# A change to a kernel

A Trainium2 kernel in raw Bass. Each change is traced through the code before it is run; then its result is given, and at the end why.

## The inputs

From the reference program:

~~~python
D_MODEL = 1024
BATCH = 1
SEQ = 512
DEPTH = 1
CHUNK = 64
Q_BLOCK = 128
MLA_HEADS = 8
MLA_NOPE = 64
MLA_ROPE = 32
MLA_QK = MLA_NOPE + MLA_ROPE
MLA_V = 64
Q_LORA = 256
KV_LORA = 128
ROPE_BASE = 10000.0
CA_HEADS = 8
CA_HEAD_DIM = 64
LEFT_CHUNKS = 8
BAND = (LEFT_CHUNKS + 1) * CHUNK
MAX_REL = 256
MLA_WIDTH = MLA_HEADS * MLA_V
CA_WIDTH = CA_HEADS * CA_HEAD_DIM
IN_WIDTHS = (Q_LORA, KV_LORA, MLA_ROPE, CA_WIDTH, CA_WIDTH, CA_WIDTH, D_MODEL, D_MODEL)
IN_WIDTH = Q_LORA + KV_LORA + MLA_ROPE + 3 * CA_WIDTH + 2 * D_MODEL
N_GROUPS = 4
EXPERTS_PER_GROUP = 8
N_EXPERTS = N_GROUPS * EXPERTS_PER_GROUP
TOP_K = 2
EXPERT_FF = 256
NORM_EPS = 1e-6
NEG_INF = -1e30
N_MOD = 6
D_MIX = 2 * D_MODEL
D_ATT = D_MIX // 2
ATT_HEAD_DIM = 64
ATT_HEADS = D_ATT // ATT_HEAD_DIM
ATT_STEPS = 128
DILATIONS = (1, 4, 16)
D_SSM = D_MIX - D_ATT
SSM_HEAD_DIM = 64
SSM_HEADS = D_SSM // SSM_HEAD_DIM
SSM_GROUPS = 2
SSM_STATE = 128
CONV_WIDTH = 4
CHUNK_2 = 128
NORM_EPS_2 = 1e-5
def setup_inputs(seed=0):
    out = dict(first_inputs(seed))
    for name, value in second_inputs(seed + 1).items():
        if name != "x":
            out[name + "_2"] = value
    return out
def setup_inputs(seed=0):
    import zlib
    import numpy as np
    out = dict(_drawn_inputs(seed))
    spreads = {}
    factors = {'g_mix': 3.245,
     'g_q': 8.0,
     'g_kv': 3.425,
     'b_re': 11.138,
     'conv_b_2': 3.549,
     'ln_b_2': 2.675,
     'b_rg': 5.2,
     'g_ffn': 2.872}
    for name, (base, spread) in spreads.items():
        noise = np.random.default_rng([zlib.crc32(name.encode()), seed]).standard_normal(out[name].shape)
        drawn = base * np.exp(spread * noise) if base else spread * noise
        out[name] = __import__('jax').numpy.asarray(drawn.astype(out[name].dtype))
    for name, factor in factors.items():
        out[name] = (out[name] * factor).astype(out[name].dtype)
    return out
~~~

## The kernel

This version passes the check below. Parts that the changes do not touch are left out, as marked.

~~~python
from contextlib import ExitStack
import numpy as np
import concourse.bass as bass
from concourse import mybir
F32 = mybir.dt.float32
I32 = mybir.dt.int32
ALU = mybir.AluOpType
ACT = mybir.ActivationFunctionType
AX_X = mybir.AxisListType.X
P = 128
T = 512
TT = T // P
D = 1024
KT = D // P
RING = 12
HG = 8
# ... lines 17 to 34 stand in the diff
V_AT, _n = {}, 0
for _name, _k in V_NAMES:
    V_AT[_name] = _n
# ... lines 38 to 45 left out
def build(nc, xT_d, vec_d, rows_d, pos_d, rel_d, wr_d, wdt_d, pre_d, moe_d, post_d, out_d):
    ctx = ExitStack()
    with ctx:
        def sb(name, shape, dt=F32):
            return ctx.enter_context(nc.sbuf_tensor(name, shape, dt))
        def sem(name):
            return ctx.enter_context(nc.semaphore(name))
        ring = sb("ring", [P, RING, D])
        RA = sb("RA", [P, KT, T])
        RB = sb("RB", [P, KT, T])
        RC = sb("RC", [P, KT, T])
        RD = sb("RD", [P, KT, T])
        RE = sb("RE", [P, KT, T])
        RF = sb("RF", [P, KT, T])
        RG = sb("RG", [P, KT, T])
        RH = sb("RH", [P, KT, T])
        SB = sb("SB", [P, 2, T])
        PB = sb("PB", [P, 2, T])
        PTB = sb("PTB", [P, 2, T])
        OTK = sb("OTK", [P, 2, T])
        SQ = sb("SQ", [P, 2, T])
        RINV = sb("RINV", [P, T])
        MASK = sb("MASK", [P, T])
        ident = sb("ident", [P, P])
        ones = sb("ones", [P, P])
        upper = sb("upper", [P, P])
        flip = sb("flip", [P, P])
        vec = sb("vec", [P, NV])
        rows = sb("rows", [P, NR])
        small = sb("small", [P, 256])
# ... lines 76 to 82 stand in the diff
        mod = small[:, 8:56]
        A1 = small[:, 56:64]
        A2 = small[:, 64:72]
# ... lines 86 to 90 left out
        cnt = small[:, 114:118]
# ... lines 92 to 104 left out
        REf = RE[:, :, :].rearrange("p a b -> p (a b)")
        RFf = RF[:, :, :].rearrange("p a b -> p (a b)")
        RDf = RD[:, :, :].rearrange("p a b -> p (a b)")
# ... lines 108 to 122 stand in the diff
        xgd = REf[:, 2048:3072].rearrange("p (h c) -> p h c", h=SSM_H)
        y_off = REf[:, 3072:4096].rearrange("p (h c) -> p h c", h=SSM_H)
        convbuf = [REf[:, 0:T + 3], REf[:, 1024:1024 + T + 3]]
        b_tok = RFf[:, 2048:3072].rearrange("p (g t n) -> p g t n", g=2, t=TT)
        state = RFf[:, 3072:4096].rearrange("p (g x) -> p g x", g=2)
        dt_t, cs_t, tot_t, adt_t, sd_t, dte_t, dec_t, tmp_t = (
            MASK[:, i * 64:(i + 1) * 64].rearrange("p (t h) -> p t h", t=TT) for i in range(8))
        cbm = OTK[:, 0, 0:256].rearrange("p (g l) -> p g l", g=2)
        delta, lnm = RH[:, 0, :], RH[:, 1, :]
        v2 = REf.rearrange("p (t d) -> p t d", t=TT)
        w_in = [sem(f"w_in{n}") for n in range(RING)]
# ... lines 134 to 139 stand in the diff
        wdt_in = sem("wdt_in")
        rev_in = sem("rev_in")
        ext_out = sem("ext_out")
# ... lines 143 to 164 left out
        g_done = sem("g_done")
        x1_ok = sem("x1_ok")
        lg_full = sem("lg_full")
# ... lines 168 to 174 stand in the diff
        st_t = sem("st_t")
        x_ev = sem("x_ev")
        sg_done = sem("sg_done")
        hid_done = sem("hid_done")
        z_ev = sem("z_ev")
        st_ev = sem("st_ev")
        y_full = sem("y_full")
        y_ev = sem("y_ev")
# ... lines 183 to 219 left out
        state_ok = sem("state_ok")
        y_tok = sem("y_tok")
        zt_ok = sem("zt_ok")
# ... lines 223 to 228 stand in the diff
        skip_ok = sem("skip_ok")
        cen_ok = sem("cen_ok")
        mu_full = sem("mu_full")
# ... lines 232 to 236 left out
        def slot(n):
            return ring[:, n % RING, :]
        def freed_pre(n):
            if n < 16:
                return ada_done, n + 1
            if n < 64:
                i, r = (n - 16) // 3, (n - 16) % 3
                return (acc, PE_S1 + i + 1) if r == 0 else (ada_done, 16 + 2 * i + r)
            if n < 67:
                return acc, PE_U + (4, 8, 16)[n - 64]
            if n < 91:
                return g_used, n - 66
            return acc, PE_O + n - 90
# ... lines 250 to 261 left out
        PE_XBC = PE_OT2 + 8
# ... lines 263 to 293 left out
        def _(sp):
            sp.dma_start(vec[:, :], vec_d).then_inc(c_in, 16)
            sp.dma_start(rows[:, :], rows_d.partition_broadcast(P)).then_inc(c_in, 16)
            for n in range(N_PRE):
# ... lines 298 to 327 stand in the diff
            for k in range(KT):
                sp.wait_ge(fin_ok, k + 1)
                sp.dma_start(out_d[k * P:(k + 1) * P, :], RC[:, k, :]).then_inc(out_done, 16)
            sp.wait_ge(out_done, 16 * KT)
        @block.tensor
        def _(pe):
            mm = nc.tensor.matmul
# ... lines 335 to 340 left out
            def arrive(n):
                pe.wait_ge(w_in[n % RING], 16 * (n // RING + 1))
            def arrive2(n):
                s = (N_PRE + n) % RING
                pe.wait_ge(w_in2[s], 16 * (n // RING + 1))
# ... lines 346 to 358 left out
            def stats(at, n, b):
                for k in range(n):
                    pe.wait_ge(sq_ready, at + k + 1)
# ... lines 362 to 371 left out
            def attend(g):
                ql, kr, vv, _ = group_ops(g)
                def scores(u):
# ... lines 375 to 379 left out
                    mm(ps[n % 2][:, 0:w], ql(h, t), kr(h, w), start=True, stop=True).then_inc(s_full, 1)
# ... lines 381 to 456 left out
            for h in range(HG):
                if h >= 2:
                    pe.wait_ge(flip_ev, h)
                mm(ps[4 + h % 2][:, :], flip[:, :], RG[:, h, :], start=True, stop=True).then_inc(flip_full, 1)
# ... lines 461 to 468 left out
            for i in range(KT):
# ... lines 470 to 480 left out
                for s, src in ((2, oaT), (3, obT)):
                    for k in range(4):
                        kk = (s - 2) * 4 + k
# ... lines 484 to 499 left out
            for i in range(KT):
                e = PE_H + i
                free_bank(e)
                t, hf = i // 2, i % 2
                for c in range(4):
                    last = nc.tensor.transpose(bank(e)[:, c * P:(c + 1) * P], hT(hf * 4 + c)[:, t * P:(t + 1) * P],
                                               ident[:, :])
                last.then_inc(acc, 1)
            pe.wait_ge(mask_ok, 1)
            for t in range(TT):
                for s in range(t + 1):
# ... lines 511 to 591 stand in the diff
            xT = lambda k: RA[:, k, :]
            for i in range(24):
                e = PE_Q2 + i
                arrive2(i)
                (column if i < 16 else column_tok)(e, slot(N_PRE + i), xT)
# ... lines 597 to 610 left out
            for i in range(8):
                e = PE_XT + i
                free_bank(e)
                t, hf = i // 2, i % 2
# ... lines 615 to 668 left out
            for i in range(8):
                e = PE_YT + i
                t, hf = i // 2, i % 2
# ... lines 672 to 701 left out
        def quad(ap):
            return ap.rearrange("p (a b) -> p a b", a=4)
# ... lines 704 to 736 left out
        def _(act):
            A = nc.scalar.activation
            links = [0]
            def link(ins):
                links[0] += 1
                ins.then_inc(act_c, 1)
                act.wait_ge(act_c, links[0])
            def evict(e, what):
                pairs, scale = what
                act.wait_ge(acc, e + 1)
                for dst, src in pairs:
                    ins = A(dst, src, ACT.Copy, scale=scale)
                ins.then_inc(ev[e % 2], 1)
            def norm(idx, at, n, b, src, ready, eps):
# ... lines 751 to 759 left out
                A(RINV[:, :], RINV[:, :], ACT.Exp, scale=-0.5).then_inc(rinv_ok, 1)
            def attend(g):
                def evict_pt(u):
# ... lines 763 to 769 left out
                    A(PTB[:, 1, 0:w], ps[3][:, 0:w], ACT.Copy).then_inc(pt_ready[1], 1)
# ... lines 771 to 790 left out
            act.dma_start(RA[:, 0:4, :], xT_d[0:T, :].rearrange("(k p) t -> p k t", p=P)).then_inc(x_in, 16)
            act.dma_start(RA[:, 4:8, :], xT_d[T:D, :].rearrange("(k p) t -> p k t", p=P)).then_inc(x_in, 16)
            act.dma_start(OTK[:, 0, :].bitcast(I32), pos_d.partition_broadcast(P)).then_inc(pos_in, 16)
# ... lines 794 to 800 left out
            A(cact, V("c", 0, 8), ACT.Silu).then_inc(cact_ok, 1)
# ... lines 802 to 804 left out
            act.dma_start(RG[:, :, :], bass.AP(ext_d.tensor, 0, [[1, P], [640, HG], [1, T]])).then_inc(bias_in, 16)
            act.wait_ge(ang_ok, 2)
            A(sinT, RH[:, 4, :], ACT.Sin)
            A(cosT, RH[:, 5, :], ACT.Sin).then_inc(rope_ok, 1)
# ... lines 809 to 824 left out
            for i in range(KT):
# ... lines 826 to 831 left out
                A(PB[:, i % 2, :], ps[b + 1][:, :], ACT.Tanh, scale=0.5).then_inc(g_tanh, 1)
            norm(3, ST_H2, KT, 2, lambda k: RA[:, k, :], lambda k: act.wait_ge(x1_ok, k + 1), eps1)
            for i in range(8):
                if i % 2:
                    e = PE_H + i
# ... lines 837 to 877 stand in the diff
                if i % 2:
                    evict(PE_Q2 + i, q2_dst(i))
# ... lines 880 to 882 left out
            for i in range(13):
                if i < 12:
# ... lines 885 to 887 left out
                    ins = A(convbuf[i % 2][:, 3:T + 3], bank(PE_XBC + i)[:, :], ACT.Copy)
                    ins.then_inc(ev[i % 2], 1)
                if i >= 1:
                    act.wait_ge(conv_ok, i)
                    tile = RG[:, i - 1, :] if i - 1 < 8 else RF[:, i - 9, :]
                    A(tile, tile, ACT.Silu).then_inc(xbc_ok, 1)
# ... lines 894 to 896 left out
            A(tmp_t[:, :, :], tmp_t[:, :, :], ACT.Ln, bias=ones[:, 0:1]).then_inc(sp2, 1)
# ... lines 898 to 905 left out
            A(dte_t[:, :, :], tmp_t[:, :, :], ACT.Exp).then_inc(sp2, 1)
            for c in range(TT):
                for q in range(4):
                    act.wait_ge(dd_ok, 4 * c + q + 1)
                    A(decay[:, 4 * q:4 * q + 4, :], decay[:, 4 * q:4 * q + 4, :], ACT.Exp).then_inc(ee_ok, 1)
# ... lines 911 to 914 left out
            for i in range(16):
# ... lines 916 to 919 left out
                A(zbuf(i), bank(e)[:, :], ACT.Silu).then_inc(ev[e % 2], 1)
# ... lines 921 to 924 left out
        def _(dve):
            v = nc.vector
            links = [0]
            def link(ins):
                links[0] += 1
                ins.then_inc(dve_c, 1)
                dve.wait_ge(dve_c, links[0])
            def evict(e, what):
                pairs, scale = what
                dve.wait_ge(acc, e + 1)
                for dst, src in pairs:
                    ins = v.tensor_scalar(dst, src, scale, None, ALU.mult) if scale != 1.0 else v.tensor_copy(dst, src)
                ins.then_inc(ev[e % 2], 1)
# ... lines 938 to 1003 left out
            for k in range(KT):
                ins = v.scalar_tensor_tensor(RB[:, k, :], RA[:, k, :], A1[:, k:k + 1], RINV[:, :], ALU.mult, ALU.mult)
# ... lines 1006 to 1035 left out
            for h in range(8):
                r = 64 if h % 2 == 0 else 32
                ins = v.tensor_tensor(RE[r:r + 32, h, :], SB[0:32, 0, :], SB[0:32, 1, :], ALU.add)
            link(ins)
            for c in range(16):
                if c % 2 == 0:
                    evict(PE_U + c, u_dst(c))
                if c in (6, 8):
# ... lines 1044 to 1048 left out
                    for h in range(4):
                        hh, o = 4 * r + h, 64 if h % 2 == 0 else 32
                        ins = v.tensor_tensor(RD[o:o + 32, hh, :], SB[32 * h:32 * h + 32, 0, :],
# ... lines 1052 to 1056 left out
            dve.sem_inc(lat_ok, 1)
# ... lines 1058 to 1066 left out
            for i in range(KT):
# ... lines 1068 to 1072 left out
                dve.sem_inc(ev[e % 2], 1)
# ... lines 1074 to 1079 left out
            dve.sem_inc(rinv_used, 1)
# ... lines 1081 to 1107 left out
            for t in range(TT):
                ins = v.tensor_tensor(el[:, t, :].rearrange("p (g e) -> p g e", g=4),
# ... lines 1110 to 1112 left out
            oh1, oh2 = r3(128, 32), OTK[:, 1, 256:384].rearrange("p (t n) -> p t n", t=TT)
# ... lines 1114 to 1118 left out
            v.tensor_tensor(lane(16, 4), top2, top1, ALU.subtract).then_inc(sp1, 1)
            link(v.tensor_tensor(chosen, oh1, oh2, ALU.add))
            dve.sem_inc(mask_ok, 1)
# ... lines 1122 to 1127 left out
            link(v.tensor_tensor(w2, w1, lane(48, 4), ALU.mult))
            link(v.tensor_tensor(oh1, oh1, w1.unsqueeze(2).to_broadcast([P, TT, 32]), ALU.mult))
            link(v.tensor_tensor(oh2, oh2, w2.unsqueeze(2).to_broadcast([P, TT, 32]), ALU.mult))
# ... lines 1131 to 1173 stand in the diff
                dve.wait_ge(y_ev, KT + 2 + q * KT)
            for k in range(KT):
                v.scalar_tensor_tensor(RA[:, k, :], RD[:, k, :], mod[:, 40 + k:41 + k], RA[:, k, :], ALU.mult,
# ... lines 1177 to 1183 left out
            dve.sem_inc(rinv_used, 1)
# ... lines 1185 to 1202 left out
            dve.sem_inc(lnm_ok, 1)
# ... lines 1204 to 1211 left out
            for i in range(12):
# ... lines 1213 to 1216 left out
                for w in range(1, 4):
                    ins = v.scalar_tensor_tensor(tile, buf[:, w:w + T], V("conv_w", 4 * i + w), tile, ALU.mult, ALU.add)
                    if w < 3:
                        link(ins)
                ins.then_inc(conv_ok, 1)
# ... lines 1222 to 1226 left out
            dve.sem_inc(sp1, 1)
# ... lines 1228 to 1231 left out
            dve.sem_inc(adt_ok, 1)
# ... lines 1233 to 1241 left out
            dve.sem_inc(cs_ok, 1)
# ... lines 1243 to 1247 left out
            for c in range(TT):
# ... lines 1249 to 1255 left out
                for q in range(4):
                    dve.wait_ge(csb_full, 4 * c + q + 1)
                    for h in range(4):
                        ins = v.tensor_scalar(decay[:, 4 * q + h, :], ps[2 + q % 2][:, h * P:(h + 1) * P],
                                              cs_t[:, c, 4 * q + h:4 * q + h + 1], 0.0, ALU.subtract, ALU.min)
                    ins.then_inc(dd_ok, 1)
                dve.wait_ge(skip_ok, c + 1)
                dve.wait_ge(yd_full, c + 1)
                for g in range(2):
                    yt = y_tokT[:, c, 8 * g:8 * g + 8, :]
                    ins = v.tensor_tensor(yt, yt, h8(ps[4 + g][:, :]), ALU.add)
                link(ins)
                if c > 0:
                    dve.wait_ge(yo_full, c)
                    for g in range(2):
                        ins = v.tensor_tensor(y_off[:, 8 * g:8 * g + 8, :], h8(ps[g][:, :]),
# ... lines 1272 to 1274 left out
                dve.sem_inc(y_tok, 1)
                if c < TT - 1:
                    dve.wait_ge(st_full, c + 1)
                    for g in range(2):
                        sv = h8(state[:, g, :])
                        if c == 0:
                            ins = v.tensor_copy(sv, h8(ps[6 + g][:, :]))
                        else:
                            link(v.tensor_tensor(sv, sv, heads(dec_t[:, c, :], 8 * g), ALU.mult))
                            ins = v.tensor_tensor(sv, sv, h8(ps[6 + g][:, :]), ALU.add)
                    link(ins)
                    dve.sem_inc(state_ok, 1)
# ... lines 1287 to 1290 left out
            for idx, reg, g in ((6, RB, "att_g"), (7, RG, "ssm_g")):
# ... lines 1292 to 1296 left out
                dve.sem_inc(rinv_used, 1)
            for i in range(KT):
# ... lines 1299 to 1303 left out
                dve.sem_inc(ev[e % 2], 1)
# ... lines 1305 to 1314 left out
        def _(pool):
            g = nc.gpsimd
            links = [0]
            def link(ins):
                links[0] += 1
                ins.then_inc(pool_c, 1)
                pool.wait_ge(pool_c, links[0])
# ... lines 1322 to 1325 left out
            link(g.affine_select(out=ident[:, :], in_=ident[:, :], compare_op=ALU.not_equal, fill=1.0, base=0,
                                 pattern=[[-1, P]], channel_multiplier=1))
            link(g.affine_select(out=upper[:, :], in_=ones[:, :], compare_op=ALU.is_ge, fill=0.0, base=0,
                                 pattern=[[1, P]], channel_multiplier=-1))
            g.memset(flip[:, :], 0.0).then_inc(flip_ev, 1)
            pool.wait_ge(flip_ev, 1)
            link(g.affine_select(out=flip[:, :], in_=flip[:, :], compare_op=ALU.not_equal, fill=1.0, base=1 - P,
# ... lines 1333 to 1338 stand in the diff
            g.memset(MASK[0:64, 448:512], NEG)
            g.memset(RD[96:128, 0:8:2, :], 0.0)
# ... lines 1341 to 1343 left out
            pool.sem_inc(zero_ok, 1)
# ... lines 1345 to 1351 left out
                g.tensor_scalar(RB[:, k, :], RB[:, k, :], mod[:, 24 + k:25 + k], None, ALU.add).then_inc(h_ok, 1)
            pool.wait_ge(pv_done, 2 * NU)
# ... lines 1354 to 1371 stand in the diff
            pool.wait_ge(lnm_ok, 1)
            for h in range(2 * HG):
                if h >= HG:
                    pool.wait_ge(biased, 2 * NU + 24 + h - HG + 1)
                link(g.tensor_scalar(RG[:, h % HG, :], delta, -float(2.0 ** (-8.0 * (h + 1) / 16)), None, ALU.mult))
                g.tensor_tensor(RG[:, h % HG, :], RG[:, h % HG, :], lnm, ALU.add).then_inc(bias_ok, 1)
            for t in range(TT):
# ... lines 1379 to 1381 left out
                g.tensor_tensor(xg_tok[:, t, :, :], xs_tok[:, t, :, :],
                                dt_t[:, t, :].unsqueeze(2).to_broadcast([P, SSM_H, SSM_P]), ALU.mult).then_inc(xg_ok, 1)
# ... lines 1384 to 1388 left out
            for c in range(TT):
# ... lines 1390 to 1396 left out
                for q in range(4):
                    pool.wait_ge(ee_ok, 4 * c + q + 1)
                    g.tensor_tensor(decay[:, 4 * q:4 * q + 4, :], decay[:, 4 * q:4 * q + 4, :],
                                    cbm[:, q // 2, :].unsqueeze(1).to_broadcast([P, 4, P]), ALU.mult).then_inc(mm_ok, 1)
# ... lines 1401 to 1412 left out
def kernel(**inputs):
# ... lines 1414 to 1416 left out
    w_in = a["w_in"][0]
# ... lines 1418 to 1435 left out
    first += [uq_t, ukv]
    for i in range(KT):
# ... lines 1438 to 1450 stand in the diff
    pair = np.stack([_tiles(out2[0:D]), _tiles(out2[D:2 * D])], 1).reshape(-1, P, D)
    post = np.concatenate([_tiles(w2[:, 0:3072]), _tiles(w2[:, 5120:6656]), _tiles(w2[:, 3072:5120]), pair], 0)
    w_rt = np.concatenate([a["w_rg"][0], a["w_re"][0]], 1).reshape(KT, P, 36).transpose(1, 0, 2)
    w_dt = w2[:, 6656:6672].reshape(KT, P, 16).transpose(1, 0, 2)
    inv = (10000.0 ** (-np.arange(16, dtype=np.float32) / np.float32(16))).astype(np.float32)
    parts = {"c": _cols(a["c"][0]), "b_ada": _cols(a["b_ada"][0]), "g_mix": _cols(a["g_mix"][0]),
# ... lines 1457 to 1461 left out
             "inv": np.tile(inv, 8)[:, None], "sign": np.tile(np.repeat(np.float32([-1, 1]), 16), 4)[:, None]}
# ... lines 1463 to 1477 left out
~~~

## The check

Each version is built for the chip and then run in the instruction-level simulator with its race detector on. The run must end, and the outputs must be finite and agree with the reference within bounds. A version can fail by a data race, a semaphore race, a deadlock, NaN or inf, wrong values, a read of memory that it has not written, or a refusal by the build. The simulator fills memory that was never written with NaN and refuses most reads of bytes that still belong to an earlier tile. The race detector takes semaphore waits and drains, with what follows from them, as order. Queue order serves between TensorE's matmuls and transposes, except in the row-tile case below; on another engine it does not order a compute instruction's write after an earlier compute instruction's read, whatever the distance. It also counts as data races, when nothing orders them, two engines on one PSUM bank and 32-partition quadrant, reads included; two matmuls from different row tiles of one tiling mode into one bank and quadrant; and two Pool instructions in which different Q7 cores both read or both write the same 16 partitions, the cores being counted from each operand's start partition. A wait on an engine's compute instruction covers its earlier compute instructions. Most reads of SBUF or PSUM bytes last written under another tensor's name are refused, padding included.

## Change 1, to the kernel above

~~~diff
--- before.py
+++ after.py
@@ -17,18 +17,14 @@
 EPS1, EPS2 = 1e-6, 1e-5
 NEG = -1e30
 MLA_SCALE = 96 ** -0.5
-N_EXP, QUAD, SLOTS = 32, 4, 64
+N_EXP, SLOTS = 32, 64
 MAXPASS = T // SLOTS
+MAX_QUADS = 12
 ALPHA = 2.0 ** 0.25
 SSM_H, SSM_P = 16, 64
 N_PRE = 16 + 48 + 3 + 24 + 8
-QUAD_TILES = 24
-N_QUADS = N_EXP // QUAD
+PAIR_TILES = 12
 N_POST = 8 * 3 + 12 + 8 + 8 + 16
-GU_AT = [0, 4, 10, 16]
-DN_AT = [8, 14, 20, 22]
-GU_END = [a + 4 for a in GU_AT]
-DN_END = [a + 2 for a in DN_AT]
 V_NAMES = [("c", 8), ("b_ada", 48), ("g_mix", 8), ("g_ffn", 8), ("g_final", 8), ("g_q", 2), ("g_kv", 1),
            ("conv_w", 48), ("conv_b", 12), ("att_g", 8), ("ssm_g", 8), ("ln_g", 8), ("ln_b", 8),
            ("inv", 1), ("sign", 1)]
@@ -76,7 +72,9 @@
         w_r = sb("w_r", [P, KT, 36])
         wdt = sb("wdt", [P, KT, 16])
         iota64 = sb("iota64", [P, SLOTS])
-        npi = sb("npi", [1, 1], I32)
+        nqi = sb("nqi", [1, 1], I32)
+        units = sb("units", [1, 2, SLOTS], I32)
+        sel = sb("sel", [P, 8])
         ps = [ctx.enter_context(nc.psum_tensor(f"ps{i}", [P, T], F32)) for i in range(8)]
         ext_d = nc.dram_tensor("ext_scratch", [HG, 640], F32, kind="Internal").ap()
         cact = small[:, 0:8]
@@ -108,15 +106,17 @@
         RHf = RH[:, :, :].rearrange("p a b -> p (a b)")
         RGf = RG[:, :, :].rearrange("p a b -> p (a b)")
         h2tok = RCf.rearrange("p (t d) -> p t d", t=TT)
-        posm = RFf[:, 0:1024 + 2 * TT]
-        combr = RFf[:, 1024:2048]
+        posm = RFf[:, 0:(MAXPASS * N_EXP + 1) * TT]
+        combr = RFf[:, 1040:1040 + N_EXP * TT]
         Zs = RFf[:, 2048:4096].rearrange("p (a d) -> p a d", a=2)
-        OH = REf[:, 0:512].rearrange("p (a t s) -> p a t s", a=2, t=TT)
-        OHW = REf[:, 512:1536].rearrange("p (a t s) -> p a t s", a=2, t=TT)
-        Xg = REf[:, 1536:2560].rearrange("p (a k s) -> p a k s", a=2, k=KT)
-        hid = REf[:, 2560:2816].rearrange("p (a f s) -> p a f s", a=2, f=2)
-        sg = REf[:, 2816:3072].rearrange("p (a x) -> p a x", a=2)
-        St = REf[:, 3072:4096].rearrange("p (a x) -> p a x", a=2)
+        OH = REf[:, 0:1024].rearrange("p (a t s) -> p a t s", a=2, t=TT)
+        OHW = REf[:, 1024:2048].rearrange("p (a t s) -> p a t s", a=2, t=TT)
+        St = REf[:, 2048:3072].rearrange("p (a x) -> p a x", a=2)
+        hid = REf[:, 3072:3584].rearrange("p (a f) -> p a f", a=2)
+        hidT = REf[:, 3584:4096].rearrange("p (a f s) -> p a f s", a=2, f=2)
+        Xg = RHf[:, 0:2048].rearrange("p (a k s) -> p a k s", a=2, k=KT)
+        sg = RHf[:, 2048:2560].rearrange("p (a x) -> p a x", a=2)
+        ranked = OTK[:, 1, 384:512].rearrange("p (a u) -> p a u", a=2)
         chosen = OTK[:, 0, 0:TT * N_EXP].rearrange("p (t e) -> p t e", t=TT)
         xs_tok, xg_tok, y_tokT = (r.rearrange("p (t h c) -> p t h c", t=TT, h=SSM_H) for r in (RCf, RHf, RDf))
         decay = REf[:, 0:2048].rearrange("p (h l) -> p h l", h=SSM_H)
@@ -134,6 +134,14 @@
         w_in2 = [sem(f"w_in2_{n}") for n in range(RING)]
         ada_done = sem("ada_done")
         moe_used = sem("moe_used")
+        dn_half = sem("dn_half")
+        ht_done = sem("ht_done")
+        ht_ev = sem("ht_ev")
+        cnt_full = sem("cnt_full")
+        flag_ok = sem("flag_ok")
+        rank_full = sem("rank_full")
+        rank_ok = sem("rank_ok")
+        list_full = sem("list_full")
         x_in = sem("x_in")
         c_in = sem("c_in")
         wr_in = sem("wr_in")
@@ -168,7 +176,7 @@
         mask_ok = sem("mask_ok")
         pos_full = sem("pos_full")
         route_ok = sem("route_ok")
-        np_ok = sem("np_ok")
+        list_ok = sem("list_ok")
         oh_ready = sem("oh_ready")
         ohw_ready = sem("ohw_ready")
         got = sem("got")
@@ -223,6 +231,7 @@
         mixn = sem("mixn")
         r_ok = sem("r_ok")
         mod_h = sem("mod_h")
+        sel_ok = sem("sel_ok")
         flip_full = sem("flip_full")
         flip_ev = sem("flip_ev")
         delta_ok = sem("delta_ok")
@@ -298,30 +307,23 @@
                 if n >= RING:
                     sp.wait_ge(*freed_pre(n - RING))
                 sp.dma_start(slot(n), pre_d[n]).then_inc(w_in[n % RING], 16)
-            for j in range(QUAD_TILES):
-                if j < RING:
-                    sp.wait_ge(*freed_pre(N_PRE + j - RING))
-                else:
-                    sp.wait_ge(moe_used, QUAD_TILES + j - RING + 1)
-                sp.dma_start(slot(N_PRE + j), moe_d[j]).then_inc(w_in[(N_PRE + j) % RING], 16)
-            with sp.Fori(1, N_QUADS) as q:
-                for j in range(QUAD_TILES):
-                    sp.wait_ge(moe_used, QUAD_TILES + j - RING + 1 + q * QUAD_TILES)
-                    sp.dma_start(slot(N_PRE + j), moe_d[bass.ds(q * QUAD_TILES + j, 1)].squeeze(0)).then_inc(
+            sp.wait_ge(list_ok, 1)
+            n_quads = sp.value_load(nqi[0:1, 0:1], min_val=1, max_val=MAX_QUADS)
+            at = [sp.value_load(units[0:1, 1, u:u + 1], min_val=0, max_val=N_EXP - 1) for u in range(2)]
+            for j in range(PAIR_TILES):
+                sp.wait_ge(*freed_pre(N_PRE + j - RING))
+                sp.dma_start(slot(N_PRE + j), moe_d[bass.ds(at[j % 2] * 6 + j // 2, 1)].squeeze(0)).then_inc(
+                    w_in[(N_PRE + j) % RING], 16)
+            with sp.Fori(1, n_quads * 2) as p:
+                at = [sp.value_load(units[0:1, 1, bass.ds(p * 2 + u, 1)], min_val=0, max_val=N_EXP - 1)
+                      for u in range(2)]
+                for j in range(PAIR_TILES):
+                    sp.wait_ge(moe_used, PAIR_TILES + 1 + j + p * PAIR_TILES)
+                    sp.dma_start(slot(N_PRE + j), moe_d[bass.ds(at[j % 2] * 6 + j // 2, 1)].squeeze(0)).then_inc(
                         w_in[(N_PRE + j) % RING], 16)
-            sp.wait_ge(np_ok, 1)
-            npass = sp.value_load(npi[0:1, 0:1], min_val=1, max_val=MAXPASS)
-            with sp.If(npass > 1):
-                with sp.Fori(1, npass) as p:
-                    with sp.Fori(0, N_QUADS) as q:
-                        for j in range(QUAD_TILES):
-                            sp.wait_ge(moe_used, QUAD_TILES + j - RING + 1 + q * QUAD_TILES
-                                       + p * (QUAD_TILES * N_QUADS))
-                            sp.dma_start(slot(N_PRE + j), moe_d[bass.ds(q * QUAD_TILES + j, 1)].squeeze(0)).then_inc(
-                                w_in[(N_PRE + j) % RING], 16)
             for n in range(N_POST):
                 if n < RING:
-                    sp.wait_ge(moe_used, QUAD_TILES + n - RING + 1 + npass * (QUAD_TILES * N_QUADS))
+                    sp.wait_ge(moe_used, PAIR_TILES + 1 + n + n_quads * (2 * PAIR_TILES))
                 else:
                     sp.wait_ge(*freed_post(n - RING))
                 sp.dma_start(slot(N_PRE + n), post_d[n]).then_inc(w_in2[(N_PRE + n) % RING], 16)
@@ -511,81 +513,103 @@
                     last = mm(ps[3][:, t * 32:t * 32 + 32], ones[:, :] if s < t else upper[:, :],
                               chosen[:, s, :], start=(s == 0), stop=(s == t))
             last.then_inc(pos_full, 1)
-            for s in range(TT):
-                last = mm(ps[4][:, 0:32], ones[:, :], chosen[:, s, :], start=(s == 0), stop=(s == TT - 1))
-            last.then_inc(pos_full, 1)
+            for r in range(4):
+                for s in range(TT):
+                    last = mm(ps[4][32 * r:32 * r + 32, 0:1], chosen[:, s, :], ones[:, 0:1], start=(s == 0),
+                              stop=(s == TT - 1))
+            last.then_inc(cnt_full, 1)
+            pe.wait_ge(flag_ok, 1)
+            mm(ps[5][:, 0:1], upper[:, :], sel[:, 6:7], start=True, stop=True)
+            mm(ps[5][:, 1:2], ones[:, :], sel[:, 6:7], start=True, stop=False)
+            mm(ps[5][:, 1:2], upper[:, :], sel[:, 7:8], start=False, stop=True)
+            mm(ps[5][:, 2:3], ones[:, :], sel[:, 6:7], start=True, stop=False)
+            mm(ps[5][:, 2:3], ones[:, :], sel[:, 7:8], start=False, stop=True).then_inc(rank_full, 1)
+            pe.wait_ge(rank_ok, 1)
+            for i in range(2):
+                for hf in range(2):
+                    last = mm(ps[5][0:1, 64 + i * SLOTS:64 + (i + 1) * SLOTS], sel[:, 2 * i + hf:2 * i + hf + 1],
+                              ranked[:, hf, :], start=(hf == 0), stop=(hf == 1))
+            last.then_inc(list_full, 1)
             pe.wait_ge(ev[0], PE_Q2 // 2)
             pe.wait_ge(ev[1], PE_Q2 // 2)
             pe.wait_ge(route_ok, 1)
-            pe.wait_ge(np_ok, 1)
-            npass = pe.value_load(npi[0:1, 0:1], min_val=1, max_val=MAXPASS)
+            pe.wait_ge(list_ok, 1)
+            n_quads = pe.value_load(nqi[0:1, 0:1], min_val=1, max_val=MAX_QUADS)
             pe.sem_inc(got, 2)
             pe.sem_inc(st_t, 2)
             pe.sem_inc(y_full, 1)
-            pe.sem_inc(moe_used, QUAD_TILES)
-            with pe.Fori(0, npass * N_QUADS) as q:
-                def warrive(j):
+            pe.sem_inc(ht_done, 2)
+            pe.sem_inc(moe_used, 2 * PAIR_TILES)
+            def gather(b, q2):
+                pe.wait_ge(oh_ready, b + 1 + q2)
+                pe.wait_ge(x_ev, b + 1 + q2)
+                for k in range(KT):
+                    for t in range(TT):
+                        last = mm(ps[k // 4][:, (k % 4) * P:(k % 4 + 1) * P], h2tok[:, t, k * P:(k + 1) * P],
+                                  OH[:, b % 2, t, :], start=(t == 0), stop=(t == TT - 1))
+                last.then_inc(got, 1)
+            gather(0, 0)
+            with pe.Fori(0, n_quads) as q:
+                def arrive_pair(b, j):
                     n = N_PRE + j
-                    pe.wait_ge(w_in[n % RING], 16 * (n // RING + 1) + q * (16 * QUAD_TILES // RING))
-                def gather(j):
-                    pe.wait_ge(oh_ready, j + 1 + q * QUAD)
-                    pe.wait_ge(x_ev, j + 1 + q * QUAD)
-                    for k in range(KT):
-                        for t in range(TT):
-                            last = mm(ps[j % 2][:, k * SLOTS:(k + 1) * SLOTS], h2tok[:, t, k * P:(k + 1) * P],
-                                      OH[:, j % 2, t, :], start=(t == 0), stop=(t == TT - 1))
-                    last.then_inc(got, 1)
-                def gate_up(j):
-                    pe.wait_ge(x_ev, j + 3 + q * QUAD)
-                    pe.wait_ge(hid_done, j + 1 + q * QUAD)
+                    pe.wait_ge(w_in[n % RING], 16 * (n // RING + 1 + b) + q * 32)
+                def gate_up(b):
+                    pe.wait_ge(x_ev, b + 2 + q * 2)
+                    pe.wait_ge(ht_ev, b + 1 + q * 2)
                     for s in range(4):
-                        warrive(GU_AT[j] + s)
-                        w = slot(N_PRE + GU_AT[j] + s)
-                        for k in range(KT):
-                            last = mm(ps[2 + j % 2][:, s * SLOTS:(s + 1) * SLOTS], w[:, k * P:(k + 1) * P],
-                                      Xg[:, j % 2, k, :], start=(k == 0), stop=(k == KT - 1))
-                        last.then_inc(moe_used, 1)
-                def down(j):
-                    pe.wait_ge(hid_done, j + 3 + q * QUAD)
-                    pr, o = j // 2, (j % 2) * SLOTS
-                    if j % 2 == 0:
-                        pe.wait_ge(z_ev, pr + 1 + q * 2)
-                    for s in range(2):
-                        warrive(DN_AT[j] + s)
+                        for u in range(2):
+                            arrive_pair(b, 2 * s + u)
+                        for k in range(2):
+                            kk = 2 * s + k
+                            for u in range(2):
+                                last = mm(ps[2 + b][u * SLOTS:(u + 1) * SLOTS, :],
+                                          Xg[:, b, kk, u * SLOTS:(u + 1) * SLOTS],
+                                          slot(N_PRE + 2 * s + u)[:, k * T:(k + 1) * T],
+                                          start=(kk == 0), stop=(kk == KT - 1))
+                        last.then_inc(moe_used, 2)
+                def down(b):
+                    pe.wait_ge(hid_done, b + 1 + q * 2)
+                    for f in range(2):
+                        last = nc.tensor.transpose(ps[2 + b][:, f * P:(f + 1) * P], hid[:, b, f * P:(f + 1) * P],
+                                                   ident[:, :])
+                    last.then_inc(ht_done, 1)
+                    pe.wait_ge(ht_ev, b + 3 + q * 2)
+                    for j in range(8, 12):
+                        arrive_pair(b, j)
                     for hf in range(2):
-                        for s in range(2):
-                            w = slot(N_PRE + DN_AT[j] + s)
-                            last = mm(ps[4 + hf][o:o + SLOTS, :], hid[:, j % 2, s, :], w[:, hf * T:(hf + 1) * T],
-                                      start=(s == 0), stop=(s == 1))
-                    last.then_inc(moe_used, 2)
-                def turn_slots(pr):
-                    pe.wait_ge(ohw_ready, 2 * pr + 2 + q * QUAD)
-                    pe.wait_ge(y_ev, pr + 1 + q * KT)
+                        pe.wait_ge(z_ev, 2 * b + hf + 1 + q * 4)
+                        for f in range(2):
+                            for u in range(2):
+                                last = mm(ps[4 + hf][u * SLOTS:(u + 1) * SLOTS, :],
+                                          hidT[:, b, f, u * SLOTS:(u + 1) * SLOTS],
+                                          slot(N_PRE + 8 + 2 * f + u)[:, hf * T:(hf + 1) * T],
+                                          start=(f == 0), stop=(f == 1))
+                        if hf == 0:
+                            last.then_inc(dn_half, 1)
+                    last.then_inc(moe_used, 4)
+                def turn_slots(b):
+                    pe.wait_ge(ohw_ready, b + 2 + q * 2)
+                    pe.wait_ge(y_ev, b + 1 + q * KT)
                     for t in range(TT):
-                        last = nc.tensor.transpose(ps[6 + pr][:, t * P:(t + 1) * P], OHW[:, pr, t, :], ident[:, :])
+                        last = nc.tensor.transpose(ps[6 + b][:, t * P:(t + 1) * P], OHW[:, b, t, :], ident[:, :])
                     last.then_inc(st_t, 1)
-                gather(0)
-                gather(1)
                 gate_up(0)
-                gather(2)
+                gather(1, q * 2)
+                down(0)
                 gate_up(1)
-                down(0)
-                gather(3)
-                gate_up(2)
+                turn_slots(0)
+                turn_slots(1)
+                gather(2, q * 2)
                 down(1)
-                turn_slots(0)
-                gate_up(3)
-                down(2)
-                turn_slots(1)
-                down(3)
-                pe.wait_ge(z_ev, 3 + q * 2)
                 pe.wait_ge(st_ev, 2 + q * 2)
                 for n in range(KT):
+                    if n % 4 == 0:
+                        pe.wait_ge(z_ev, 5 + n // 4 + q * 4)
                     if n >= 2:
                         pe.wait_ge(y_ev, n + 1 + q * KT)
-                    for pr in range(2):
-                        last = mm(ps[6 + n % 2][:, :], Zs[:, pr, n * P:(n + 1) * P], St[:, pr, :], start=(pr == 0),
-                                  stop=(pr == 1))
+                    for b in range(2):
+                        last = mm(ps[6 + n % 2][:, :], Zs[:, b, n * P:(n + 1) * P], St[:, b, :], start=(b == 0),
+                                  stop=(b == 1))
                     last.then_inc(y_full, 1)
             stats(ST_F, KT, 2)
             pe.wait_ge(x2_ok, KT)
@@ -837,41 +861,44 @@
                     evict(e, ([(tok_dst(h2tok, i // 2, 1), bank(e)[:, :])], 1.0))
             act.wait_ge(sp1, 1)
             A(SB[:, 0, 32:52], SB[:, 0, 0:20], ACT.Exp).then_inc(sp2, 1)
-            act.wait_ge(np_ok, 1)
-            npass = act.value_load(npi[0:1, 0:1], min_val=1, max_val=MAXPASS)
-            act.sem_inc(x_ev, 2)
-            act.sem_inc(z_ev, 1)
-            with act.Fori(0, npass * N_QUADS) as q:
-                def tiles(n):
-                    return QUAD_TILES + n + q * QUAD_TILES
-                def gathered(j):
-                    act.wait_ge(got, j + 3 + q * QUAD)
-                    act.wait_ge(moe_used, tiles(GU_END[j - 2] if j >= 2 else GU_END[j + 2] - QUAD_TILES))
-                    A(Xg[:, j % 2, :, :], ps[j % 2][:, :].rearrange("p (k s) -> p k s", k=KT), ACT.Copy).then_inc(x_ev, 1)
-                def gate(j):
-                    act.wait_ge(moe_used, tiles(GU_END[j]))
-                    act.wait_ge(hid_done, j + 1 + q * QUAD)
-                    A(sg[:, j % 2, :], ps[2 + j % 2][:, 0:2 * SLOTS], ACT.Silu).then_inc(sg_done, 1)
-                def downs(pr):
-                    act.wait_ge(moe_used, tiles(DN_END[2 * pr + 1]))
+            act.wait_ge(list_ok, 1)
+            n_quads = act.value_load(nqi[0:1, 0:1], min_val=1, max_val=MAX_QUADS)
+            act.sem_inc(x_ev, 1)
+            act.sem_inc(z_ev, 2)
+            act.sem_inc(ht_ev, 2)
+            def gathered(b, q2, q24):
+                act.wait_ge(got, b + 3 + q2)
+                act.wait_ge(moe_used, PAIR_TILES * b + 8 + q24)
+                A(Xg[:, b % 2, 0:4, :], quad(ps[0][:, :]), ACT.Copy)
+                A(Xg[:, b % 2, 4:8, :], quad(ps[1][:, :]), ACT.Copy).then_inc(x_ev, 1)
+            gathered(0, 0, 0)
+            with act.Fori(0, n_quads) as q:
+                def gate(b):
+                    act.wait_ge(moe_used, PAIR_TILES * (b + 2) + 8 + q * (2 * PAIR_TILES))
+                    A(sg[:, b, :], ps[2 + b][:, 0:256], ACT.Silu).then_inc(sg_done, 1)
+                def turned_hidden(b):
+                    act.wait_ge(ht_done, b + 3 + q * 2)
+                    act.wait_ge(moe_used, PAIR_TILES * b + 12 + q * (2 * PAIR_TILES))
+                    A(hidT[:, b, :, :], ps[2 + b][:, 0:256].rearrange("p (f s) -> p f s", f=2),
+                      ACT.Copy).then_inc(ht_ev, 1)
+                def downs(b):
                     act.wait_ge(y_full, 1 + q * KT)
-                    A(Zs[:, pr, 0:T], ps[4][:, :], ACT.Copy)
-                    A(Zs[:, pr, T:D], ps[5][:, :], ACT.Copy).then_inc(z_ev, 1)
-                def turned(pr):
-                    act.wait_ge(st_t, 3 + pr + q * 2)
-                    act.wait_ge(y_full, 1 + q * KT)
-                    A(St[:, pr, :], ps[6 + pr][:, :], ACT.Copy).then_inc(st_ev, 1)
-                gathered(0)
-                gathered(1)
+                    act.wait_ge(dn_half, b + 1 + q * 2)
+                    A(Zs[:, b, 0:T], ps[4][:, :], ACT.Copy).then_inc(z_ev, 1)
+                    act.wait_ge(moe_used, PAIR_TILES * (b + 3) + q * (2 * PAIR_TILES))
+                    A(Zs[:, b, T:D], ps[5][:, :], ACT.Copy).then_inc(z_ev, 1)
+                def turned(b):
+                    act.wait_ge(st_t, 3 + b + q * 2)
+                    A(St[:, b, :], ps[6 + b][:, :], ACT.Copy).then_inc(st_ev, 1)
                 gate(0)
-                gathered(2)
+                gathered(1, q * 2, q * (2 * PAIR_TILES))
+                turned_hidden(0)
+                downs(0)
                 gate(1)
-                gathered(3)
-                gate(2)
-                downs(0)
                 turned(0)
-                gate(3)
                 turned(1)
+                gathered(2, q * 2, q * (2 * PAIR_TILES))
+                turned_hidden(1)
                 downs(1)
             norm(4, ST_F, KT, 2, lambda k: RA[:, k, :], lambda k: act.wait_ge(x1_ok, KT + k + 1), eps1)
             for i in range(24):
@@ -1131,43 +1158,56 @@
             dve.wait_ge(pv_done, 2 * NU)
             def et(ap, p=0):
                 return ap[:, p * P:(p + 1) * P].rearrange("p (e t) -> p t e", t=TT)
-            for p in range(MAXPASS):
-                ins = v.tensor_tensor(et(combr, p), oh1, oh2, ALU.add)
-            link(ins)
-            dve.wait_ge(pos_full, 2)
+            link(v.tensor_tensor(et(combr), oh1, oh2, ALU.add))
+            dve.wait_ge(pos_full, 1)
             link(v.tensor_tensor(el, ps[3][:, 0:128].rearrange("p (t n) -> p t n", t=TT), chosen, ALU.mult))
             for p in range(MAXPASS):
                 ins = v.tensor_scalar(et(posm, p), el, -1.0 - p * SLOTS, None, ALU.add)
+            v.memset(posm[:, MAXPASS * P:(MAXPASS * N_EXP + 1) * TT], -1.0)
             link(ins)
             dve.sem_inc(route_ok, 1)
-            link(v.tensor_reduce(cnt[:, 0:1], ps[4][:, 0:32], AX_X, ALU.max))
-            link(v.tensor_scalar(cnt[:, 1:2], cnt[:, 0:1], 1.0 / SLOTS, (SLOTS - 1) / SLOTS - 0.5 + 1 / 128, ALU.mult,
-                                 ALU.add))
-            v.tensor_copy(npi[0:1, 0:1], cnt[0:1, 1:2]).then_inc(np_ok, 1)
-            dve.wait_ge(np_ok, 1)
-            npass = dve.value_load(npi[0:1, 0:1], min_val=1, max_val=MAXPASS)
+            dve.wait_ge(cnt_full, 1)
+            dve.wait_ge(sel_ok, 1)
+            link(v.tensor_scalar(sel[:, 6:8], sel[:, 4:6], ps[4][:, 0:1], None, ALU.is_lt))
+            dve.sem_inc(flag_ok, 1)
+            dve.wait_ge(rank_full, 1)
+            link(v.tensor_tensor(cnt[:, 0:2], ps[5][:, 0:2], sel[:, 6:8], ALU.mult))
+            link(v.tensor_scalar(cnt[:, 0:2], cnt[:, 0:2], 1.0, None, ALU.subtract))
+            for hf in range(2):
+                ins = v.tensor_scalar(ranked[:, hf, :], iota64[:, :], cnt[:, hf:hf + 1], None, ALU.is_equal)
+            link(ins)
+            link(v.tensor_scalar(cnt[:, 2:3], ps[5][:, 2:3], 0.25, 0.75 - 0.5 + 0.125, ALU.mult, ALU.add))
+            dve.sem_inc(rank_ok, 1)
+            link(v.tensor_copy(nqi[0:1, 0:1], cnt[0:1, 2:3]))
+            dve.wait_ge(list_full, 1)
+            link(v.tensor_scalar(units[0:1, 0, :], ps[5][0:1, 64:128], float(MAXPASS * N_EXP), None, ALU.add))
+            link(v.tensor_copy(units[0:1, 1, :], ps[5][0:1, 128:192]))
+            dve.sem_inc(list_ok, 1)
+            n_quads = dve.value_load(nqi[0:1, 0:1], min_val=1, max_val=MAX_QUADS)
             dve.wait_ge(y0_ok, 1)
-            dve.sem_inc(hid_done, 2)
             dve.sem_inc(y_ev, 2)
-            def one_hot(q, j):
-                dve.wait_ge(got, j + 1 + q * QUAD)
-                if j >= 2:
-                    dve.wait_ge(ohw_ready, j - 1 + q * QUAD)
-                at = bass.ds(q * (QUAD * TT) + j * TT, TT) if not isinstance(q, int) else slice(j * TT, (j + 1) * TT)
-                v.tensor_tensor(OH[:, j % 2, :, :], iota64[:, :].unsqueeze(1).to_broadcast([P, TT, SLOTS]),
-                                posm[:, at].unsqueeze(2).to_broadcast([P, TT, SLOTS]),
-                                ALU.is_equal).then_inc(oh_ready, 1)
+            def one_hot(b, q2):
+                dve.wait_ge(got, b + 1 + q2)
+                if b:
+                    dve.wait_ge(ohw_ready, b + q2)
+                for u in range(2):
+                    at = units[0:1, 0, bass.ds(q2 * 2 + 2 * b + u, 1)] if b else units[0:1, 0, u:u + 1]
+                    block_no = dve.value_load(at, min_val=0, max_val=MAXPASS * N_EXP)
+                    ins = v.tensor_tensor(OH[:, b % 2, :, u * SLOTS:(u + 1) * SLOTS],
+                                          iota64[:, :].unsqueeze(1).to_broadcast([P, TT, SLOTS]),
+                                          posm[:, bass.ds(block_no * TT, TT)].unsqueeze(2).to_broadcast([P, TT, SLOTS]),
+                                          ALU.is_equal)
+                ins.then_inc(oh_ready, 1)
             one_hot(0, 0)
-            one_hot(0, 1)
-            with dve.Fori(0, npass * N_QUADS) as q:
-                for j in range(QUAD):
-                    one_hot(q, j + 2)
-                    dve.wait_ge(sg_done, j + 1 + q * QUAD)
-                    dve.wait_ge(moe_used, QUAD_TILES + (DN_END[j - 2] if j >= 2 else DN_END[j + 2] - QUAD_TILES)
-                                + q * QUAD_TILES)
-                    v.tensor_tensor(hid[:, j % 2, :, :], sg[:, j % 2, :].rearrange("p (f s) -> p f s", f=2),
-                                    ps[2 + j % 2][:, 2 * SLOTS:4 * SLOTS].rearrange("p (f s) -> p f s", f=2),
-                                    ALU.mult).then_inc(hid_done, 1)
+            with dve.Fori(0, n_quads) as q:
+                def hidden(b):
+                    dve.wait_ge(sg_done, b + 1 + q * 2)
+                    dve.wait_ge(ht_done, b + 1 + q * 2)
+                    v.tensor_tensor(hid[:, b, :], sg[:, b, :], ps[2 + b][:, 256:512], ALU.mult).then_inc(hid_done, 1)
+                one_hot(1, q * 2)
+                hidden(0)
+                one_hot(2, q * 2)
+                hidden(1)
                 for n in range(KT):
                     dve.wait_ge(y_full, n + 2 + q * KT)
                     v.tensor_tensor(RD[:, n, :], RD[:, n, :], ps[6 + n % 2][:, :], ALU.add).then_inc(y_ev, 1)
@@ -1333,6 +1373,14 @@
                                  pattern=[[1, P]], channel_multiplier=1))
             pool.sem_inc(consts, 1)
             g.iota(iota64[:, :], [[1, SLOTS]], base=0, channel_multiplier=0, allow_small_or_imprecise_dtypes=True)
+            for hf in range(2):
+                link(g.iota(sel[:, hf:hf + 1], [[0, 1]], base=hf * P - MAXPASS * N_EXP, channel_multiplier=1,
+                            allow_small_or_imprecise_dtypes=True))
+                for r in range(4):
+                    link(g.iota(sel[32 * r:32 * r + 32, 2 + hf:3 + hf], [[0, 1]], base=0, channel_multiplier=1,
+                                allow_small_or_imprecise_dtypes=True))
+                    link(g.memset(sel[32 * r:32 * r + 32, 4 + hf:5 + hf], float((4 * hf + r) * SLOTS)))
+            pool.sem_inc(sel_ok, 1)
             pool.wait_ge(rev_in, 16)
             g.tensor_copy(ext_row[:, 0:255], ext_row[:, 255:256].to_broadcast([HG, 255])).then_inc(ext_ok, 1)
             link(g.memset(MASK[:, :], 0.0))
@@ -1354,18 +1402,20 @@
             link(g.memset(RD[:, :, :], 0.0))
             pool.sem_inc(y0_ok, 1)
             pool.wait_ge(route_ok, 1)
-            pool.wait_ge(np_ok, 1)
-            npass = pool.value_load(npi[0:1, 0:1], min_val=1, max_val=MAXPASS)
-            with pool.Fori(0, npass * N_QUADS) as q:
-                for j in range(QUAD):
-                    at = bass.ds(q * (QUAD * TT) + j * TT, TT)
-                    if j % 2 == 0:
-                        pool.wait_ge(st_t, j // 2 + 1 + q * 2)
-                    pool.wait_ge(oh_ready, j + 1 + q * QUAD)
-                    o = (j % 2) * SLOTS
-                    g.tensor_tensor(OHW[:, j // 2, :, o:o + SLOTS], OH[:, j % 2, :, :],
-                                    combr[:, at].unsqueeze(2).to_broadcast([P, TT, SLOTS]),
-                                    ALU.mult).then_inc(ohw_ready, 1)
+            pool.wait_ge(list_ok, 1)
+            n_quads = pool.value_load(nqi[0:1, 0:1], min_val=1, max_val=MAX_QUADS)
+            pool.sem_inc(ohw_ready, 1)
+            with pool.Fori(0, n_quads) as q:
+                for b in range(2):
+                    pool.wait_ge(st_t, b + 1 + q * 2)
+                    pool.wait_ge(oh_ready, b + 1 + q * 2)
+                    for u in range(2):
+                        e = pool.value_load(units[0:1, 1, bass.ds(q * 4 + 2 * b + u, 1)], min_val=0, max_val=N_EXP - 1)
+                        ins = g.tensor_tensor(OHW[:, b, :, u * SLOTS:(u + 1) * SLOTS],
+                                              OH[:, b, :, u * SLOTS:(u + 1) * SLOTS],
+                                              combr[:, bass.ds(e * TT, TT)].unsqueeze(2).to_broadcast([P, TT, SLOTS]),
+                                              ALU.mult)
+                    ins.then_inc(ohw_ready, 1)
             pool.wait_ge(x2_ok, KT)
             g.iota(delta, [[-1, T]], base=T - P, channel_multiplier=1, allow_small_or_imprecise_dtypes=True)
             g.iota(OTK[:, 0, :].bitcast(I32), [[-1, T]], base=2 * T - P, channel_multiplier=1).then_inc(delta_ok, 1)
@@ -1438,13 +1488,8 @@
         first += [ga[i:i + 1], gb[i:i + 1], oab[i:i + 1]]
     first += [_tiles(a["w_out"][0])]
     pre = np.concatenate(first, 0)
-    moe = np.empty((N_QUADS, QUAD_TILES, P, D), np.float32)
-    for j in range(QUAD):
-        gate = a["w_gate"][0][j::QUAD].reshape(N_QUADS, KT, P, 2, P).transpose(0, 3, 2, 1, 4).reshape(N_QUADS, 2, P, D)
-        up = a["w_up"][0][j::QUAD].reshape(N_QUADS, KT, P, 2, P).transpose(0, 3, 2, 1, 4).reshape(N_QUADS, 2, P, D)
-        moe[:, GU_AT[j]:GU_AT[j] + 2] = gate
-        moe[:, GU_AT[j] + 2:GU_AT[j] + 4] = up
-        moe[:, DN_AT[j]:DN_AT[j] + 2] = a["w_down"][0][j::QUAD].reshape(N_QUADS, 2, P, D)
+    gu = np.concatenate([a["w_gate"][0], a["w_up"][0]], 2).reshape(N_EXP, 4, 2, P, T).transpose(0, 1, 3, 2, 4)
+    moe = np.concatenate([gu.reshape(N_EXP, 4, P, D), a["w_down"][0].reshape(N_EXP, 2, P, D)], 1)
     moe = moe.reshape(-1, P, D)
     w2 = a["w_in_2"][0]
     out2 = a["w_out_2"][0]
~~~

### Trace

1. The hunks, in order.
 - Constants: `QUAD`, `QUAD_TILES` and the `GU_AT` tables go; `MAX_QUADS = 12` and `PAIR_TILES = 12` come.
 - Buffers: `nqi`, `units` [1,2,64] and `sel` [P,8] are new. Views change in RF (`posm`, `combr`), RE (OH, OHW, St, hid, hidT), RH (Xg, sg) and OTK (`ranked`).
 - Semaphores: nine new, and `np_ok` becomes `list_ok`.
 - SP: weight loads by pairs, with expert numbers from `units`.
 - PE: counts in ps[4], ranks and list in ps[5], then a loop over two batches of two units.
 - ACT, DVE and Pool: matching loops. Pool fills `sel`. The host repacks `moe`.

2. Space. Ring 49152, eight regions 131072, five [P,2,T] 20480, RINV and MASK 4096, four [P,P] 2048: 206848 bytes. vec 708, small 1024, w_r 1152, wdt 512, iota64 256, units 512, sel and nqi about 64: 211076. Against about 208 KiB (about 212,800) this leaves about 1,700 bytes for `rows`, whose NR is not printed; growth is about 550 bytes. That stays slightly open. The regions: OH ends at 1024, OHW 2048, St 3072, hid 3584, hidT 4096; Xg ends at 2048 and sg at 2560. No overlap.

3. Block list. `chosen` as stationary [128,32] gives the count of expert e on partition 32r+e of ps[4], for four column tiles. `sel[:, 4+hf]` holds (4hf+r)*64, so `sel < count` flags block (4hf+r)*32+e, which equals hf*128+p. `sel[:, hf]` is that number minus 256, and `sel[:, 2+hf]` is e. The sliced iota depends on counting channels from the operand's first partition, which the Trainium skill does not say; this stays a small doubt. `upper` gives an inclusive prefix; column 1 adds `ones` times the first half. Flag times prefix minus 1 is the rank, or -1 for no block. Unfilled positions sum to 0, so `units[0]` becomes 256 and `units[1]` 0.

4. Can the list overflow? 1024 choices give at most floor((1024+63*32)/64) = 47 units, so 12 quads. 0.25N+0.375 is 1.375 for N=4 and 1.625 for N=5, so nearest rounding gives the ceiling, as the old formula's offset of -0.5 also expects. The last `one_hot(2)` reads index 44+4+1 = 49 < 64. Block 256 addresses posm 1024:1028, the end of the view.

5. Who writes posm 1024:1028? `v.memset(posm[:, MAXPASS * P:...` stands before `link(ins)`, and the link sits on the tensor_scalar before it. Is the memset uncovered? The later `link(v.tensor_scalar(sel[:, 6:8]...` is waited for and covers earlier DVE instructions before `one_hot`; nobody else reads posm. Closed. Pool reads only combr, linked before `route_ok`.

6. PSUM in the preparation. A `start=True` in ps[5] clears written bits, not data; column 0 is complete when column 1 starts, and column 1 when column 2 starts. The skill's PSUM page says that two groups open at once in one bank and quadrant cannot both use `first_mm`. DVE reads ps[4] after `cnt_full`, PE goes on after `flag_ok`, DVE reads ps[5] after `rank_full`, and PE writes it again only after `rank_ok`, which follows the link on `ps[5][:, 2:3]`. The pointer scalar in PSUM reads one [P,1] value; `tensor_tensor` takes one PSUM input. Pool's `sel` writes are each linked, and `sel_ok` covers the earlier iota64 too.

7. SP. Slot for j holds unit j%2, tile j//2. Host tile s has row p with two k-blocks of 512 (gate 256, up 256), matching `slot(...)[:, k * T:(k + 1) * T]`; tiles 4 and 5 are down. The largest index is 31*6+5 = 191 of 192. For p=1, j=0 waits moe_used 25, which gate_up(0) s=0 raises from 24 to 26; j=8..11 wait 33..36, met by down's +4. p=2, j=0 waits 37, met at 38. Arrival: n=99 is slot 3's ninth load, 144 = 16*(8+1); n=108 is slot 0's tenth, 160. b adds 16 and q adds 32. Post loads wait 13+n+24*n_quads, the last batch's releases. Closed.

8. Gather. `got` starts at 2 and `x_ev` at 1. gather(0) needs x_ev 1; gathered(0) needs got 3 and makes x_ev 2; gather(1) needs 2, and gate_up(0) needs 2. gathered(1) makes 3 for gate_up(1) and gather(2); gathered(2) makes 4 for the next gate_up(0). Xg reuse: gathered(2) waits 32, the end of gate_up(0); at q=1, gathered(1) waits 44, the end of gate_up(1). OH reuse: one_hot(2) waits got 3 and ohw_ready 2 (gather(0) and Pool b=0); at q=1, one_hot(1) waits 4 and 3. Both readers are covered.

9. Hidden. ACT reads ps[2+b] at moe_used 32 or 44. DVE reads it only after `sg_done`, so there is no joint read. PE transposes after `hid_done`; ACT copies at ht_done 3 or 4; PE proceeds at ht_ev 3 or 4, and the next trip's gate_up(0) needs 3. `hid[b]` is rewritten at ht_done 3 or 4 on trip 1, after its transpose. The gate and up accumulations interleave u on partitions 0-63 and 64-127, different quadrants with the same rows, so neither clears the other's bits.

10. Down and output. `z_ev` starts at 2: down waits 1,2,3,4, then 5,6 on trip 1; each downs(b) adds two. Thus ps[4] and ps[5] are evacuated before reuse. The final product needs 5 for n=0 (Zs half 0) and 6 for n=4. Zs rewrite waits y_full 1+8q, which also covers St, since downs(0) stands before turned(0) in the ACT queue. turn_slots waits y_ev 9 and 10 on trip 1, where DVE has read n=6 (ps[6]) and n=7 (ps[7]). OHW reuse waits st_t 3 and 4.

11. Cycle? DVE: one_hot(1), hidden(0), one_hot(2), hidden(1). PE: gate_up(0), gather(1), down(0), gate_up(1), turns, gather(2), down(1). ACT: gate(0), gathered(1), turned_hidden(0), downs(0), gate(1), turns, gathered(2), turned_hidden(1), downs(1). down(0) needs turned_hidden(0), behind gathered(1), whose gather(1) PE issued earlier. gather(2) needs one_hot(2), which needs gather(0) and Pool b=0. Pool b=1 needs only one_hot(1) and an old st_t. Every wait points backward. On the last trip gather(2) finds one_hot(2) with empty units.

12. RH after the loop: Pool's `g.iota(delta...` writes RHf 0:512, which gathered(2) wrote last. Is it ordered? PE's output product waits z_ev 6 of the last trip, increments that ACT issues after gathered(2), and x2_ok follows that output. Before the loop, the first Xg write follows got 3, hence PE, DVE and Pool's `y0_ok`. Closed by `pe.wait_ge(z_ev, 5 + n // 4 + q * 4)`.

13. Weighing. No count or order fails. Small doubts remain about the undisclosed NR and the partition base of a sliced iota. The riskiest new access is ACT's write of Xg into RH, closed by the z_ev wait in step 12. The version is expected to pass.

Verdict before the run: it passes the check (chance of passing: 82 in 100).

### Result

The version passed the check.

## Why change 1 passed

A near version failed with a data race:

~~~text
RaceCondition: Serialization hazard (Pool instruction with Q7 core 2 writing SBUF partitions 32-47 then Pool instruction with Q7 core 0 writing SBUF partitions 32-47): the earlier instruction is Pool instruction #15 and engine Pool is only synchronized with Pool instructions through #13 when the current instruction issues; two Q7 cores both reading, or both writing, the same 16 SBUF partitions at the same time can corrupt data and hang the Pool engine (seen on trn2 hardware). Make the Pool engine wait for the earlier instruction's completion before it issues the current one.
Earlier instruction:
[cut]
~~~

From that version to this one:

~~~diff
--- before.py
+++ after.py
@@ -1375,11 +1375,10 @@
             g.iota(iota64[:, :], [[1, SLOTS]], base=0, channel_multiplier=0, allow_small_or_imprecise_dtypes=True)
             for hf in range(2):
-                g.iota(sel[:, hf:hf + 1], [[0, 1]], base=hf * P - MAXPASS * N_EXP, channel_multiplier=1,
-                       allow_small_or_imprecise_dtypes=True)
+                link(g.iota(sel[:, hf:hf + 1], [[0, 1]], base=hf * P - MAXPASS * N_EXP, channel_multiplier=1,
+                            allow_small_or_imprecise_dtypes=True))
                 for r in range(4):
-                    g.iota(sel[32 * r:32 * r + 32, 2 + hf:3 + hf], [[0, 1]], base=0, channel_multiplier=1,
-                           allow_small_or_imprecise_dtypes=True)
-                    ins = g.memset(sel[32 * r:32 * r + 32, 4 + hf:5 + hf], float((4 * hf + r) * SLOTS))
-            link(ins)
+                    link(g.iota(sel[32 * r:32 * r + 32, 2 + hf:3 + hf], [[0, 1]], base=0, channel_multiplier=1,
+                                allow_small_or_imprecise_dtypes=True))
+                    link(g.memset(sel[32 * r:32 * r + 32, 4 + hf:5 + hf], float((4 * hf + r) * SLOTS)))
             pool.sem_inc(sel_ok, 1)
             pool.wait_ge(rev_in, 16)
~~~

The place most easily broken is Pool's filling of `sel`. `g.iota(sel[:, hf:hf + 1]` starts at partition 0, so core 2 writes partitions 32-47. With r = 1, `sel[32 * r:32 * r + 32, 2 + hf:3 + hf]` starts at partition 32, so core 0 writes those same partitions. The columns differ, but the rule goes by partitions: two different cores may not both write the same 16 unless a Pool wait that covers the earlier instruction, or an explicit drain on Pool, stands between them. That rule comes from the message and the stated check; the Trainium skill's GPSIMD page adds that consecutive Pool instructions are no barrier between cores.

In this version every iota and memset of `sel` stands inside `link(...)`, which increments `pool_c` and waits for it. The near version had only one `link(ins)` after both trips of `hf`, and the detector stopped at core 2 then core 0 on partitions 32-47. The pair is likely the full-height iota and the r = 1 iota; the message as cut does not name them. The `iota64` write before the loop has no link, but it and the first `sel` iota both start at 0, so the core map is equal, and the first link's wait covers both before any shifted start.

On a chip. No chip run of this version is shown, and a pass in the simulator leaves that open.

The trace in hindsight. The forecast was right. Step 6 comes nearest to the deciding place: it records that "Pool's `sel` writes are each linked", but uses this only for the readers' order and does not test the shifted core map, which makes a wait or an explicit drain necessary between the full-height iota and the r = 1 slice, and again between the shifted slices of the first trip and the full-height iota of the second. Step 13 names the write of Xg as the riskiest access instead.

The recount agrees: 211076 bytes, at most 47 units and 12 quads, waits 25, 33 to 36 and 37, arrivals 144 and 160.

The result settles the space left open by the unprinted NR in step 2 and, for the simulator, the channel base of the sliced iota in step 3. Step 4's rounding rested on the old formula, and the run agrees with it.

To carry over. When a change adds Pool writes to partition slices with different starts, count the Q7 cores from each operand's start and check for a completion wait or an explicit drain on Pool between any two that put different cores on the same 16 partitions, even if the columns are disjoint.
